# MoE combine path: residual staged in DRAM, expert outputs scattered with accumulate-add, sums reloaded into x

A Trainium2 kernel in raw Bass, reviewed for correctness before it was run.

## The reference

~~~python
import math
import jax
import jax.numpy as jnp
from jax import lax
import numpy as np
D_MODEL = 2048
BATCH = 1
SEQ = 256
DEPTH = 2
CHUNK = 64
Q_BLOCK = 128
HEAD_DIM = 128
N_HEADS = D_MODEL // HEAD_DIM
H_SB = N_HEADS // 3
H_FOX = N_HEADS // 3
H_DIFF = N_HEADS - H_SB - H_FOX
MIX_WIDTH = N_HEADS * HEAD_DIM
DIFF_HALF = HEAD_DIM // 2
N_IN = 3 * MIX_WIDTH + H_FOX
N_EXPERTS = 16
N_GROUPS = 4
EXPERTS_PER_GROUP = N_EXPERTS // N_GROUPS
TOP_K = 2
D_EXPERT = D_MODEL // 4
EPS = 1e-6
kernel_name = 'hybrid_diff_sb_fox_groupmoe_trunk'
def _split_points():
    wa, wb, wc = H_DIFF * HEAD_DIM, H_SB * HEAD_DIM, H_FOX * HEAD_DIM
    widths = [wa, wa, wa, wb, wb, wb, wc, wc, wc]
    pts, acc = [], 0
    for w in widths:
        acc += w
        pts.append(acc)
    return pts
def rms_norm(x, g):
    xf = x.astype(jnp.float32)
    y = xf * lax.rsqrt(jnp.mean(xf * xf, axis=-1, keepdims=True) + EPS)
    return (y * g.astype(jnp.float32)).astype(x.dtype)
def to_heads(t, n_heads, d):
    b, s, _ = t.shape
    return t.reshape(b, s, n_heads, d).transpose(0, 2, 1, 3)
def from_heads(t):
    b, h, s, d = t.shape
    return t.transpose(0, 2, 1, 3).reshape(b, s, h * d)
def _to_blocks(t):
    b, h, s = t.shape[:3]
    t = t.reshape((b, h, s // Q_BLOCK, Q_BLOCK) + t.shape[3:])
    return jnp.moveaxis(t, 2, 0)
def _from_blocks(o):
    o = jnp.moveaxis(o, 0, 2)
    b, h, nb, qb, d = o.shape
    return o.reshape(b, h, nb * qb, d)
def diff_attention(q1, q2, k1, k2, v, lam, slopes):
    seq = k1.shape[2]
    kpos = jnp.arange(seq)
    scale = DIFF_HALF ** -0.5
    def block(args):
        q1b, q2b, start = args
        qpos = start + jnp.arange(Q_BLOCK)
        allowed = (kpos[None, :] // CHUNK) <= (qpos[:, None] // CHUNK)
        dist = jnp.abs(qpos[:, None] - kpos[None, :]).astype(jnp.float32)
        bias = jnp.where(allowed[None], -slopes[:, None, None] * dist[None], -jnp.inf)
        s1 = jnp.einsum('bhqd,bhkd->bhqk', q1b, k1).astype(jnp.float32) * scale + bias
        s2 = jnp.einsum('bhqd,bhkd->bhqk', q2b, k2).astype(jnp.float32) * scale + bias
        w = jax.nn.softmax(s1, axis=-1) - lam * jax.nn.softmax(s2, axis=-1)
        return jnp.einsum('bhqk,bhkd->bhqd', w.astype(v.dtype), v)
    starts = jnp.arange(seq // Q_BLOCK) * Q_BLOCK
    return _from_blocks(lax.map(block, (_to_blocks(q1), _to_blocks(q2), starts)))
def stick_breaking_attention(q, k, v):
    seq = k.shape[2]
    kpos = jnp.arange(seq)
    scale = HEAD_DIM ** -0.5
    def block(args):
        qb, start = args
        qpos = start + jnp.arange(Q_BLOCK)
        strict = kpos[None, :] < qpos[:, None]
        z = jnp.einsum('bhqd,bhkd->bhqk', qb, k).astype(jnp.float32) * scale
        log_keep = jnp.where(strict, jax.nn.log_sigmoid(-z), 0.0)
        between = lax.cumsum(log_keep, axis=3, reverse=True) - log_keep
        a = jnp.where(strict, jnp.exp(jax.nn.log_sigmoid(z) + between), 0.0)
        return jnp.einsum('bhqk,bhkd->bhqd', a.astype(v.dtype), v)
    starts = jnp.arange(seq // Q_BLOCK) * Q_BLOCK
    return _from_blocks(lax.map(block, (_to_blocks(q), starts)))
def forgetting_attention(q, k, v, dcum):
    seq = k.shape[2]
    kpos = jnp.arange(seq)
    scale = HEAD_DIM ** -0.5
    def block(args):
        qb, dq, start = args
        qpos = start + jnp.arange(Q_BLOCK)
        causal = kpos[None, :] <= qpos[:, None]
        logits = jnp.einsum('bhqd,bhkd->bhqk', qb, k).astype(jnp.float32) * scale
        logits = logits + dq[..., :, None] - dcum[:, :, None, :]
        logits = jnp.where(causal, logits, -jnp.inf)
        p = jax.nn.softmax(logits, axis=-1)
        return jnp.einsum('bhqk,bhkd->bhqd', p.astype(v.dtype), v)
    starts = jnp.arange(seq // Q_BLOCK) * Q_BLOCK
    return _from_blocks(lax.map(block, (_to_blocks(q), _to_blocks(dcum), starts)))
def moe_ffn(h, w_router, router_bias, wg, wu, wd):
    b, s, d = h.shape
    t = h.reshape(b * s, d)
    scores = jax.nn.sigmoid((t @ w_router).astype(jnp.float32))
    sel = scores + router_bias.astype(jnp.float32)
    grp = sel.reshape(-1, N_GROUPS, EXPERTS_PER_GROUP)
    group_score = lax.top_k(grp, TOP_K)[0].sum(-1)
    best_group = jnp.argmax(group_score, axis=-1)
    in_group = (jnp.arange(N_EXPERTS) // EXPERTS_PER_GROUP)[None, :] == best_group[:, None]
    _, idx = lax.top_k(jnp.where(in_group, sel, -jnp.inf), TOP_K)
    gate = jnp.take_along_axis(scores, idx, axis=-1)
    gate = gate / jnp.sum(gate, axis=-1, keepdims=True)
    combine = jnp.sum(jax.nn.one_hot(idx, N_EXPERTS, dtype=jnp.float32) * gate[..., None], axis=1)
    hg = jnp.einsum('nd,edf->nef', t, wg)
    hu = jnp.einsum('nd,edf->nef', t, wu)
    act = jax.nn.silu(hg) * hu * combine[:, :, None].astype(t.dtype)
    out = jnp.einsum('nef,efd->nd', act, wd)
    return out.reshape(b, s, d)
def setup_inputs(seed: int = 0) -> dict:
    key = jax.random.key(seed)
    ks = jax.random.split(key, 24)
    f32 = jnp.float32
    nrm = lambda k, shape, sc: jax.random.normal(k, shape, f32) * sc
    gain = lambda k, shape: 1.0 + 0.02 * jax.random.normal(k, shape, f32)
    res_scale = (2.0 * DEPTH) ** -0.5
    return {
        'x': jax.random.normal(ks[0], (BATCH, SEQ, D_MODEL), f32),
        'attn_norm': gain(ks[1], (DEPTH, D_MODEL)),
        'w_in': nrm(ks[2], (DEPTH, D_MODEL, N_IN), D_MODEL ** -0.5),
        'b_forget': jax.random.uniform(ks[3], (DEPTH, H_FOX), f32, 1.0, 6.0),
        'qnorm_diff': gain(ks[4], (DEPTH, DIFF_HALF)),
        'knorm_diff': gain(ks[5], (DEPTH, DIFF_HALF)),
        'lam_q1': nrm(ks[6], (DEPTH, DIFF_HALF), 0.1),
        'lam_k1': nrm(ks[7], (DEPTH, DIFF_HALF), 0.1),
        'lam_q2': nrm(ks[8], (DEPTH, DIFF_HALF), 0.1),
        'lam_k2': nrm(ks[9], (DEPTH, DIFF_HALF), 0.1),
        'subln_diff': gain(ks[10], (DEPTH, HEAD_DIM)),
        'onorm_sb': gain(ks[11], (DEPTH, HEAD_DIM)),
        'qnorm_fox': gain(ks[12], (DEPTH, HEAD_DIM)),
        'knorm_fox': gain(ks[13], (DEPTH, HEAD_DIM)),
        'onorm_fox': gain(ks[14], (DEPTH, HEAD_DIM)),
        'w_out': nrm(ks[15], (DEPTH, MIX_WIDTH, D_MODEL), MIX_WIDTH ** -0.5 * res_scale),
        'ffn_norm': gain(ks[16], (DEPTH, D_MODEL)),
        'w_router': nrm(ks[17], (D_MODEL, N_EXPERTS), D_MODEL ** -0.5),
        'router_bias': nrm(ks[18], (N_EXPERTS,), 0.01),
        'w_gate': nrm(ks[19], (DEPTH, N_EXPERTS, D_MODEL, D_EXPERT), D_MODEL ** -0.5),
        'w_up': nrm(ks[20], (DEPTH, N_EXPERTS, D_MODEL, D_EXPERT), D_MODEL ** -0.5),
        'w_down': nrm(ks[21], (DEPTH, N_EXPERTS, D_EXPERT, D_MODEL), D_EXPERT ** -0.5 * res_scale),
    }
def reference(x, attn_norm, w_in, b_forget, qnorm_diff, knorm_diff, lam_q1, lam_k1, lam_q2, lam_k2,
              subln_diff, onorm_sb, qnorm_fox, knorm_fox, onorm_fox, w_out, ffn_norm,
              w_router, router_bias, w_gate, w_up, w_down):
    b, s, _ = x.shape
    slopes = jnp.exp2(-8.0 * jnp.arange(1, H_DIFF + 1, dtype=jnp.float32) / H_DIFF)
    pts = _split_points()
    for l in range(DEPTH):
        xn = rms_norm(x, attn_norm[l])
        proj = xn @ w_in[l]
        qa, ka, va, qb, kb, vb, qc, kc, vc, fc = jnp.split(proj, pts, axis=-1)
        qa = rms_norm(qa.reshape(b, s, H_DIFF, 2, DIFF_HALF).transpose(0, 2, 1, 3, 4), qnorm_diff[l])
        ka = rms_norm(ka.reshape(b, s, H_DIFF, 2, DIFF_HALF).transpose(0, 2, 1, 3, 4), knorm_diff[l])
        lam_init = 0.8 - 0.6 * math.exp(-0.3 * l)
        lam = (jnp.exp(jnp.sum(lam_q1[l].astype(jnp.float32) * lam_k1[l].astype(jnp.float32)))
               - jnp.exp(jnp.sum(lam_q2[l].astype(jnp.float32) * lam_k2[l].astype(jnp.float32)))
               + lam_init)
        oa = diff_attention(qa[..., 0, :], qa[..., 1, :], ka[..., 0, :], ka[..., 1, :],
                            to_heads(va, H_DIFF, HEAD_DIM), lam, slopes)
        oa = rms_norm(oa, subln_diff[l]) * (1.0 - lam_init)
        ob = stick_breaking_attention(to_heads(qb, H_SB, HEAD_DIM), to_heads(kb, H_SB, HEAD_DIM),
                                      to_heads(vb, H_SB, HEAD_DIM))
        ob = rms_norm(ob, onorm_sb[l])
        log_f = jax.nn.log_sigmoid((fc + b_forget[l]).astype(jnp.float32))
        dcum = jnp.cumsum(log_f, axis=1).transpose(0, 2, 1)
        oc = forgetting_attention(rms_norm(to_heads(qc, H_FOX, HEAD_DIM), qnorm_fox[l]),
                                  rms_norm(to_heads(kc, H_FOX, HEAD_DIM), knorm_fox[l]),
                                  to_heads(vc, H_FOX, HEAD_DIM), dcum)
        oc = rms_norm(oc, onorm_fox[l])
        mixed = jnp.concatenate([from_heads(oa), from_heads(ob), from_heads(oc)], axis=-1)
        x = x + mixed @ w_out[l]
        x = x + moe_ffn(rms_norm(x, ffn_norm[l]), w_router, router_bias, w_gate[l], w_up[l], w_down[l])
    return x
_drawn_inputs = setup_inputs
def setup_inputs(seed=0):
    import zlib
    import numpy as np
    out = dict(_drawn_inputs(seed))
    spreads = {}
    factors = {}
    for name, (base, spread) in spreads.items():
        noise = np.random.default_rng([zlib.crc32(name.encode()), seed]).standard_normal(out[name].shape)
        drawn = base * np.exp(spread * noise) if base else spread * noise
        out[name] = jnp.asarray(drawn.astype(out[name].dtype))
    for name, factor in factors.items():
        out[name] = (out[name] * factor).astype(out[name].dtype)
    return out
~~~

## The kernel before

This version passed the check below.

Parts that the change does not touch are left out, as marked.

~~~python
from contextlib import ExitStack, contextmanager
import numpy as np
import concourse.bass as bass
from concourse import mybir
F32 = mybir.dt.float32
F32R = mybir.dt.float32r
I32 = mybir.dt.int32
U32 = mybir.dt.uint32
ALU = mybir.AluOpType
ACT = mybir.ActivationFunctionType
AX = mybir.AxisListType.X
P = 128
D, SEQ, DEPTH = 2048, 256, 2
NT = SEQ // P
NC = D // P
HD = 128
NH = D // HD
HB = HC = NH // 3
HA = NH - HB - HC
WIN = 3 * D
FPAD = HC + 1
NE, NG, F = 16, 4, D // 4
EG = NE // NG
EPS = 1e-6
SLOTS = P // 2
STACK = 2 * SLOTS
BIG = 1e30
NOWHERE = 1048576.0
COLS = 512
UNIT = 4 * COLS
HALF = UNIT // 2
PART = 2 * D * F // (P * UNIT)
IN_UNITS = WIN * D // (P * UNIT)
OUT_UNITS = D * D // (P * UNIT)
EXP_UNITS = 3 * D * F // (P * UNIT)
NBLOCKS = (IN_UNITS + OUT_UNITS) // 4
RAW = 4
DEEP = 8
CUT = 4
DEEP_CUT = 6
QA, KA, VA = 0, HA * HD, 2 * HA * HD
QB, KB, VB = 3 * HA * HD, (3 * HA + HB) * HD, (3 * HA + 2 * HB) * HD
QC = 3 * (HA + HB) * HD
KC, VC = QC + HC * HD, QC + 2 * HC * HD
HEADS = [(g, i) for i in range(HA) for g in "abc" if i < {"a": HA, "b": HB, "c": HC}[g]]
QKV = {"a": (QA, KA, VA), "b": (QB, KB, VB), "c": (QC, KC, VC)}
MIX = {"a": 0, "b": HA, "c": HA + HB}
KIND = [g for g, _ in HEADS]
NORM_AT = [sum({"a": 4, "b": 0, "c": 2}[g] for g in KIND[:i]) for i in range(NH + 1)]
NORMS = NORM_AT[NH]
LATE = NH - 8
Q_AT = [3 * HD * i if i < LATE else 3 * HD * LATE + 2 * HD * (i - LATE) for i in range(NH)]
K_AT = [q + HD for q in Q_AT]
V_AT = [3 * HD * i + 2 * HD if i < LATE else 3 * HD * LATE + HD * (2 * (NH - LATE) + i - LATE) for i in range(NH)]
SPAN = P + SEQ
ROWS = (slice(0, P), slice(P, SPAN))
SM = {}
# ... lines 58 to 62 left out
SMALL = _at
CN = {}
# ... lines 65 to 70 left out
CONST = _at
IN_HALVES, OUT_HALVES = 2 * IN_UNITS, 2 * OUT_UNITS
HALVES = IN_HALVES + OUT_HALVES
LEAD = CUT - 1
QK_BLOCK = [((V_AT[i] if i < LATE else K_AT[i]) + HD - 1) // COLS for i in range(NH)]
NORMED = {j: [i for i in range(NH) if QK_BLOCK[i] == j and KIND[i] != "b"] for j in range(IN_UNITS // 4 - 1)}
TURN = dict(zip((19, 23, 28, 31, 36, 43, 51, 55, 60, 63, 67, 71, 75, 78, 84, 87), range(NH)))
BEGIN = {i: n for n, i in TURN.items()}
LATE_OUTPUT = (89, 90, 91, 92, 96, 96, 97, 97)
# ... lines 80 to 87 left out
SCORE = steps_at(1)
SOFT = steps_at(2)
EXPS = steps_at(3)
WEIGH = steps_at(4)
MIDDLE = steps_at({"a": 5, "b": 6, "c": 5})
BACK = steps_at({"a": 6, "b": 8, "c": 6})
SUMMED = steps_at(7)
STICK = steps_at(9)
OUTPUT = steps_at({"a": 6, "b": 9, "c": 6}, 0)
OUT = steps_at({"a": 7, "b": 10, "c": 7}, 1)
PAIR = {39: (0, 2), 68: (2, 4), 92: (4, 5), 96: (5, 6), 99: (6, 8)}
MIXED = {91: (0,), 92: (1,), 93: (2,), 94: (3,), 97: (4,), 98: (5,), 100: (6, 7)}
MIX_BANK = (0, 1, 0, 1, 2, 3, 2, 3)
XT = {"mid": {PART + 3: 0, 2 * PART: 1}, "first": {2: 0, PART: 1}, "last": {}}
XT_MOVE = {f: {h + DEEP_CUT + 1: g for h, g in at.items()} for f, at in XT.items()}
FIRST = 2
TABLES = 12
EARLY = 6
PLAN = {"first": "g" * PART + "u" * PART, "mid": "gggguuggddggdduudduudduu",
        "last": "g" * PART + "dd" + "u" * PART + "dddddd", "end": "d" * PART}
GATED_AT = {kind: PLAN[kind].rindex("g") for kind in ("first", "mid", "last")}
GATE_OUT = {"first": GATED_AT["first"] + DEEP_CUT, "mid": GATED_AT["mid"] + DEEP_CUT, "last": GATED_AT["last"] + 4}
GATE_SIGMOID = {"first": GATE_OUT["first"] + 1, "mid": GATE_OUT["mid"] + 2, "last": GATE_OUT["last"] + 2}
GATE_SILU = {"first": GATE_OUT["first"] + 2, "mid": GATE_OUT["mid"] + 4, "last": GATE_OUT["last"] + 2}
GATE_TURN = {"first": GATED_AT["first"] + 2, "mid": GATED_AT["mid"] + 2, "last": GATE_OUT["last"] - 1}
UP_OUT = DEEP_CUT - 1
UP_TURN = 1
UP_DONE = PLAN["last"].rindex("u")
LAST_UP_OUT = UP_DONE + 2
LAST_UP_TURN = UP_DONE + 1
LAST_GATED = UP_DONE + 3
LAST_ACT = UP_DONE + 5
LAST = NE - 2
END_BANK = (0, 1, 6, 7)
JOIN_BANK = (4, 2, 0, 6)
STORE = {PLAN["mid"].rindex("d") + DEEP_CUT - 3 * PART + k: n for n, k in enumerate((0, 1, 3, 5))}
# ... lines 124 to 127 left out
def shape_constants():
# ... lines 129 to 141 left out
    put("causal", np.where(j <= i, 0.0, -BIG))
    put("slot", np.arange(SLOTS)[None, :])
    put("fold", i % SLOTS == np.arange(SLOTS)[None, :])
    put("token", 2 * (np.arange(P)[:, None] + P * np.arange(NT)[None, :]) - NOWHERE)
    put("gcode", np.tile(NG - np.arange(NG), NT)[None, :])
    put("ecode", np.tile(NE - np.arange(NE), NT)[None, :])
    return t
FIXED = {
    "gain_landed": (16, 0), "small_landed": (32, 0), "rows_stored": (16 * NT, 0),
    "raw_landed5": (0, 2 * NE * EXP_UNITS), "raw_landed7": (0, 2 * NE * EXP_UNITS), "picks_filled": (32, 0), "picks_landed0": (0, 16 * NT), "picks_landed1": (0, 16 * NT), "last_out": (0, 4),
    "joined": (0, 4), "x_ready": (2 * NT, 0), "x_cols": (4, 4), "sq_ready": (HA + HC, 0), "gains_ready": (1, 0), "rows_squared": (2, 0),
    "rows_ready": (NT, 0), "rows_gained": (1, 0), "root_ready": (1, 0), "gain_free": (1, 0), "t_banked": (3 * NC // 2, 0), "t_hi": (3 * NC // 2, 0),
    "t_lo": (3 * NC // 2, 0), "qk_ready": (IN_UNITS // 4 - 1, 0), "f_hi": (1, 0), "f_lo": (1, 0), "f_banked": (1, 0), "f_ready": (1, 0),
    "f_log": (1, 0), "logf_ready": (1, 0), "lam_dots": (1, 0), "lam_exp": (1, 0), "d_banked": (1, 0),
    "d_ready": (1, 0), "d_turned": (1, 0), "dT_ready": (1, 0),
    "qk_banked": (NH, 0), "qkT_ready": (NH, 0), "s_banked": (NH, 0), "z_ready": (HB, 0),
    "soft_ready": (HB, 0), "keep_ready": (HB, 0), "sum_ready": (HB, 0), "a_ready": (HB, 0),
# ... lines 159 to 166 left out
class Tally:
# ... lines 168 to 177 left out
    def due(self, k, n=1):
# ... lines 179 to 191 left out
        return value
    def fence(self):
        self.e.sem_inc(self.sems["fence"], 1)
    def by(self, k, n):
        return self.due(k, n - self.n.get(k, 0))
    def ahead(self, k, n):
        value = self.due(k, n)
        self.n[k] -= n
# ... lines 200 to 242 left out
            for k in self.n:
                if k not in self.reg:
                    assert self.n[k] - before.get(k, 0) in (0, FIXED[k][1]), (k, self.n[k])
                    self.n[k] = before.get(k, 0)
            e.reg_add(self.rounds, self.rounds, 1)
def trunk(nc, x_in, in_units, forget_w, out_units, expert_units, norms, small_in, const_in, router_in,
          rows_dram, picks_dram, out):
    with ExitStack() as ctx:
        def sb(name, shape, dt=F32):
            return ctx.enter_context(nc.sbuf_tensor(name, shape, dt))
        def sem(name):
            return ctx.enter_context(nc.semaphore(name))
        bank = [ctx.enter_context(nc.psum_tensor(f"bank{i}", [P, COLS], F32)) for i in range(8)]
# ... lines 256 to 275 left out
        dcum = sb("dcum", [P, NT, HC])
        ndcT = sb("ndcT", [HC, SEQ])
        lam = sb("lam", [P, 4])
        rx = sb("rx", [P, NT])
        gains = sb("gains", [P, 2, NC])
        inv_sum = sb("inv_sum", [P, HC, NT])
        out_stat = sb("out_stat", [P, 3, NT, NH])
        in_round = sb("in_round", [P, 2, NT])
        more = sb("more", [1, 2])
        again = sb("again", [1, 1], I32)
        tok_at = sb("tok_at", [P, NE, 1], U32)
        put_at = sb("put_at", [P, NE, 1], U32)
        turned_qk = qkT[:, :, :, :].rearrange("p a b n -> p (a b n)")
        def table(at, width, form=None, **sizes):
            ap = turned_qk[:, at:at + width]
            return ap.rearrange(form, **sizes) if form else ap
        route = table(0, 8 * NT * NE, "p (k t n) -> p k t n", k=8, t=NT)
        pairs = table(256, 6 * NT * NG, "p (g n) -> p g n", n=6)
        few = table(304, 6 * NT * NG, "p (k g) -> p k g", k=6)
# ... lines 295 to 304 left out
        strict = const[:, CN["before"][0]:CN["before2"][1]]
        score = wide[:, 0:4 * SPAN].rearrange("p (a b n) -> p a b n", a=2, b=2)
        chosen = wide[:, :].rearrange("p (t n s) -> p t n s", t=NT, n=NE)
        router_raw = rows[:, 0, 0:NC * NE].rearrange("p (c n) -> p c n", c=NC)
        spare = proj[:, :, :].rearrange("p t n -> p (t n)")
        ring = [raw[:, j, :] for j in range(RAW)] + [spare[:, j * UNIT:(j + 1) * UNIT] for j in range(DEEP - RAW)]
        gathered = [spare[:, 4 * D + b * HALF:4 * D + (b + 1) * HALF] for b in range(2)]
        picked = [spare[:, 4 * D:5 * D], spare[:, 5 * D:6 * D], rows[:, 0, :], wide[:, :]]
        last_rows = rows[SLOTS:STACK, 1, :]
        back = [table(192, P), table(852, P)]
        spare_cut = xl[:, :, :].rearrange("p (k c) n -> p k (c n)", k=4)
        high = [wh[:, j, :] for j in range(CUT)] + [spare_cut[:, j, :] for j in range(2)]
        low = [wl[:, j, :] for j in range(CUT)] + [spare_cut[:, 2 + j, :] for j in range(2)]
        squared = [spare[:, (4 + t) * D:(5 + t) * D] for t in range(NT)]
        expert_out = [rows[:, 0, b * HALF:(b + 1) * HALF] for b in range(2)]
        stacked = [xh[:, b * (NC // 2):(b + 1) * (NC // 2), :].rearrange("p c (k n) -> p (c k) n", n=STACK)
                   for b in range(2)]
# ... lines 322 to 336 left out
        S = {n: sem(n) for n in (
# ... lines 338 to 352 left out
        def _(e):
# ... lines 354 to 356 left out
            for t in range(NT):
                e.dma_start(x[:, t, :], x_in[t * P:(t + 1) * P, :]).then_inc(S["x_landed"], 16)
            e.dma_start(const[:, late:CONST], const_in[:, late:CONST]).then_inc(S["const_landed"], 16)
            t_ = tally(e, counted=("lo_ready", "proj_free"))
            def load(units, at, slots=RAW, behind=RAW):
                for j in range(slots):
                    e.wait_ge(S["lo_ready"], t_.due("lo_ready", 2) + 2 * (DEEP - (behind if j < RAW else slots)))
                    e.dma_start(ring[j], units[bass.ds(at + j, 1)].rearrange("o p n -> (o p) n"))\
                        .then_inc(S[f"raw_landed{j}"], 16)
            for layer in t_.layers():
                with t_.loop(e.Fori(0, IN_UNITS // RAW)) as i:
                    load(in_units, layer * IN_UNITS + i * RAW)
                with t_.loop(e.Fori(0, OUT_UNITS // RAW)) as i:
                    load(out_units, layer * OUT_UNITS + i * RAW)
                e.wait_ge(S["proj_free"], t_.due("proj_free"))
                t_.fence()
                with t_.one_round():
                    load(expert_units, layer * (NE * EXP_UNITS), DEEP)
                    with t_.loop(e.Fori(1, NE * EXP_UNITS // DEEP)) as i:
                        load(expert_units, layer * (NE * EXP_UNITS) + i * DEEP, DEEP, DEEP)
                    t_.decide()
                    e.wait_ge(S["picks_landed1"], t_.due("picks_landed1", 16 * NT))
                    t_.fence()
            for j in range(4):
                e.wait_ge(S["x_cols"], t_.due("x_cols") + 4 * DEPTH)
                for t in range(NT):
                    c = slice(j * COLS, (j + 1) * COLS)
                    e.dma_start(out[t * P:(t + 1) * P, c], x[:, t, c]).then_inc(S["out_stored"], 16)
            e.wait_ge(S["out_stored"], 16 * 4 * NT)
        @block.gpsimd
        def _(e):
            t_ = tally(e, start={"out_ready": 1},
                       counted=("xt_banked", "out_ready", "scattered0", "scattered1"))
            for layer in t_.layers():
                e.dma_start(small[:, :], small_in[bass.ds(layer, 1)].rearrange("o p n -> (o p) n"))\
                    .then_inc(S["small_landed"], 16)
                e.dma_start(fcr[:, :, :], forget_w[bass.ds(layer, 1)].rearrange("o p c n -> (o p) c n"))\
                    .then_inc(S["small_landed"], 16)
                e.wait_ge(S["dT_ready"], t_.due("dT_ready"))
                t_.fence()
                for k in range(2):
                    e.dma_start(picks_dram[k * SEQ:(k + 1) * SEQ, :], x_in).then_inc(S["picks_filled"], 16)
                e.wait_ge(S["gain_free"], t_.due("gain_free"))
                t_.fence()
                e.dma_start(wide[:, :], norms[bass.ds(layer, 1)].to_broadcast([P, D]))\
                    .then_inc(S["gain_landed"], 16)
                for t in range(NT):
                    e.wait_ge(S["rows_ready"], t_.due("rows_ready"))
                    t_.fence()
                    e.dma_start(rows_dram[t * P:(t + 1) * P, :], rows[:, t, :]).then_inc(S["rows_stored"], 16)
                e.wait_ge(S["rows_stored"], t_.due("rows_stored", 16 * NT))
                e.wait_ge(S["picks_filled"], t_.due("picks_filled", 32))
                t_.fence()
                def gather(k):
                    e.indirect_dma_start(gathered[k % 2], None, rows_dram.rearrange("r (h n) -> (r h) n", h=2),
                                         bass.IndirectOffsetOnAxis(ap=tok_at[:, k % NE, :], axis=0),
                                         bounds_check=2 * SEQ - 1, oob_is_err=False)\
                        .then_inc(S[f"gather_landed{k % 2}"], 16)
                def scatter(k):
                    e.wait_ge(S["out_ready"], t_.due("out_ready"))
                    t_.fence()
                    e.indirect_dma_start(picks_dram.rearrange("r (h n) -> (r h) n", h=2),
                                         bass.IndirectOffsetOnAxis(ap=put_at[:, k, :], axis=0),
                                         expert_out[k % 2], None,
                                         bounds_check=4 * SEQ - 1, oob_is_err=False)\
                        .then_inc(S[f"scattered{k % 2}"], 16)
                def freed(k):
                    e.wait_ge(S[f"scattered{k % 2}"], t_.due(f"scattered{k % 2}", 16))
                    t_.fence()
                    e.sem_inc(S["out_free"], 1)
                with t_.one_round():
# ... lines 428 to 431 left out
                    for k in range(NE + 1):
# ... lines 433 to 439 left out
                            gather(k + 2)
                        if k >= 3:
                            freed(k - 3)
                        if 2 <= k < LAST + 2:
                            scatter(k - 2)
                    t_.decide()
                    for k in range(2 * NT):
                        if k % NT == 0:
                            slot = f"raw_landed{DEEP - 3 + k}"
                            e.wait_ge(S[slot], t_.due(slot, 16 * NE * EXP_UNITS // DEEP))
                            t_.fence()
                        e.dma_start(picked[k], picks_dram[k * P:(k + 1) * P, :])\
                            .then_inc(S[f"picks_landed{k // NT}"], 16)
                    for k in range(2):
                        e.wait_ge(S[f"picks_landed{k}"], t_.due(f"picks_landed{k}", 16 * NT))
                    e.wait_ge(S["out_ready"], t_.due("out_ready", NE - LAST))
        @block.scalar
        def _(e):
            act_ = nc.scalar.activation
            t_ = tally(e, start={"block_out": 2}, counted=(
                "cut_free", "block_out", *(f"raw_landed{j}" for j in range(DEEP)),
                "xt_banked", "gate_turned", "act_ready", "out_free", "act_done"))
            normed = [i for j in sorted(NORMED) for i in NORMED[j]]
            def cut(h, slots=RAW, first=0):
                j = (first + h // 2) % slots
                if h % 2 == 0:
                    e.wait_ge(S[f"raw_landed{j}"], t_.due(f"raw_landed{j}", 16))
                e.wait_ge(S["cut_free"], t_.due("cut_free"))
                act_(wh[:, h % CUT, :], ring[j][:, h % 2 * HALF:(h % 2 + 1) * HALF], ACT.Copy)\
                    .then_inc(S["hi_ready"], 1)
            def part_cut(h, at, kind):
                j = (at + h // 2) % DEEP
                if h % 2 == 0:
                    e.wait_ge(S[f"raw_landed{j}"], t_.due(f"raw_landed{j}", 16))
                e.wait_ge(S["cut_free"], t_.due("cut_free"))
                act_(high[part_slot(h, kind)], ring[j][:, h % 2 * HALF:(h % 2 + 1) * HALF], ACT.Copy)\
# ... lines 476 to 480 left out
            def normal_rows(t):
                act_(rows[:, t, :], rows[:, t, :], ACT.Copy, scale=stat[:, 2, t, 0:1]).then_inc(S["rows_ready"], 1)
            def turned_hi(g, gain, m):
                e.wait_ge(S["t_banked"], t_.due("t_banked"))
# ... lines 485 to 496 left out
            for layer in t_.layers():
# ... lines 498 to 569 left out
                def during(n):
                    if n in (5, 6):
                        if n == 5:
                            e.wait_ge(S["x_ready"], t_.due("x_ready", NT))
                        ins = square_rows(slice(0, D), 0, (n - 5,))
                        if n == 6:
# ... lines 576 to 588 left out
                    if n == 20:
                        e.wait_ge(S["d_turned"], t_.due("d_turned"))
                        act_(ndcT[:, :], bank[6][0:HC, 0:SEQ], ACT.Copy, scale=-1.0).then_inc(S["dT_ready"], 1)
                    for i in OUT.get(n, ()):
                        output(i)
# ... lines 594 to 622 left out
                e.wait_ge(S["block_out"], t_.by("block_out", NBLOCKS))
                e.wait_ge(S["x_ready"], t_.due("x_ready", NT))
                square_rows(slice(D - COLS, D), 0).then_inc(S["rows_squared"], 1)
                for g in range(6, 8):
                    turned_hi(g, layer_gain(1), 4 + g % 4)
                e.wait_ge(S["r_summed"], t_.due("r_summed"))
                act_(route[:, 0, :, :], route[:, 0, :, :], ACT.Exp, scale=-1.0).then_inc(S["r_exp"], 1)
                e.wait_ge(S["root_ready"], t_.due("root_ready"))
                e.wait_ge(S["rows_gained"], t_.due("rows_gained"))
# ... lines 632 to 636 left out
                def half_done(n, h):
                    e.wait_ge(S["cut_free"], t_.ahead("cut_free", n + DEEP_CUT - h))
                def gate_out():
                    act_(wide_act, bank[0][:, :], ACT.Copy).then_inc(S["gate_out"], 1)
# ... lines 641 to 645 left out
                def act_hi(places=(STACK, 0), to=actT):
# ... lines 647 to 649 left out
                    ins.then_inc(S["act_hi"], 1)
                def store(b, k, n, joined=False):
                    if k == 0:
                        e.wait_ge(S["out_free"], t_.due("out_free"))
# ... lines 654 to 660 left out
                def last_store(k):
                    if k == 0:
                        e.wait_ge(S["out_free"], t_.due("out_free"))
                    act_(last_rows[:, k * COLS:(k + 1) * COLS], bank[END_BANK[k]][SLOTS:STACK, :], ACT.Copy,
                         scale=last_weight[SLOTS:STACK, 2:3]).then_inc(S["last_out"], 1)
                def step(b, k, kind, stores=True):
                    at = 0 if kind == "first" or b == 1 else 4
# ... lines 668 to 691 left out
                with t_.one_round():
# ... lines 693 to 708 left out
                    t_.due("cut_free", DEEP_CUT - CUT)
                    e.wait_ge(S["last_out"], t_.due("last_out", 4))
                    e.sem_inc(S["out_ready"], 1)
        @block.tensor
        def _(e):
# ... lines 714 to 808 left out
            def output(i):
                at, w = V_AT[i], weights[i]
                if i in (LATE, LATE + 4):
                    e.wait_ge(S["block_out"], t_.ahead("block_out", 1))
                if KIND[i] == "b":
                    at_least("aT_ready", KIND[:i + 1].count("b"))
# ... lines 815 to 844 left out
            def up_half(b, m, h, j):
# ... lines 846 to 852 left out
                last.then_inc(S["cut_free"], 1)
            def down_half(h, j, end=False):
                if h == 0:
                    if not end:
# ... lines 857 to 885 left out
            def join():
                for j in range(4):
                    e.wait_ge(S["last_out"], t_.due("last_out"))
                    for t in range(NT):
                        last = mm(bank[JOIN_BANK[j] + t][:, :], back[t],
# ... lines 891 to 893 left out
            def step(b, kind):
# ... lines 895 to 908 left out
                if kind != "last":
                    e.wait_ge(S["xt_lo"], t_.ahead("xt_lo", 1))
            e.sem_inc(S["cut_free"], CUT)
            e.wait_ge(S["start_landed"], 32)
            e.wait_ge(S["router_ready"], 2)
            for layer in t_.layers():
# ... lines 915 to 936 left out
                def next_rows(h):
                    if h >= 4:
                        at_least("t_lo", NC + h - 3)
                    if h == 4:
                        e.wait_ge(S["block_out"], t_.ahead("block_out", 1))
                    if h < 6:
                        turn_group(x, h, 4 + h % 4)
                    if h >= 4:
                        route_rows(h - 4)
                for g in range(NC // 2):
                    if g % 2 == 0:
                        e.wait_ge(S["x_cols"], t_.due("x_cols"))
                    if g == 2:
                        e.wait_ge(S["x_cols"], t_.ahead("x_cols", 2))
                    if g >= 4:
                        at_least("t_lo", g - 3)
# ... lines 953 to 955 left out
                for n in range(4, HALVES):
# ... lines 957 to 970 left out
                    for g in MIXED.get(n, ()):
                        at_least("mix_scaled", g + 1)
                        if g in (0, 4):
                            e.wait_ge(S["block_out"], t_.ahead("block_out", 1))
                        if g >= 2:
                            at_least("t_lo", NC // 2 + g - 1)
                        turn_group(rows, g, MIX_BANK[g])
                    if n >= HALVES - 8:
                        next_rows(n - HALVES + 8)
                e.wait_ge(S["x_ready"], t_.due("x_ready", 2 * NT))
                for g in range(6, 8):
                    turn_group(x, g, 4 + g % 4)
# ... lines 983 to 995 left out
                with t_.one_round():
                    e.sem_inc(S["cut_free"], DEEP_CUT - CUT)
                    e.wait_ge(S["out_ready"], t_.ahead("out_ready", 1))
                    list_slots(range(FIRST))
                    list_slots(range(FIRST, EARLY))
# ... lines 1001 to 1003 left out
                    e.wait_ge(S["xt_lo"], t_.due("xt_lo"))
                    e.wait_ge(S["xt_lo"], t_.ahead("xt_lo", 1))
                    step(0, "first")
                    with t_.loop(e.Fori(0, NE // 2 - 1)):
# ... lines 1008 to 1015 left out
        def _(e):
# ... lines 1017 to 1066 left out
            def mix_gain(c):
                return sml("go" + KIND[c])
            def scaled_heads(ap, r, n):
                view = ap.rearrange("p (h n) -> p h n", h=n)
                width = view.shape[2]
# ... lines 1072 to 1090 left out
            for layer in t_.layers():
# ... lines 1092 to 1268 left out
                def during(n):
# ... lines 1270 to 1273 left out
                    if n == 7:
                        e.wait_ge(S["x_ready"], t_.due("x_ready", NT))
                        e.wait_ge(S["rows_squared"], t_.due("rows_squared"))
                        inverse_root(stat, 0, 1, {D: (0, 1)}, rx[:, :].unsqueeze(2))
# ... lines 1278 to 1326 left out
                e.sem_inc(S["root_ready"], 1)
                e.wait_ge(S["x_ready"], t_.due("x_ready", NT))
                R = lambda k: route[:, k, :, :]
                G = lambda k: route[:, k, :, :].rearrange("p t (g n) -> p (t g) n", n=EG)
                def over(ap, n):
                    return ap.unsqueeze(2).to_broadcast([P, ap.shape[1], n])
                e.wait_ge(S["r_banked"], t_.due("r_banked"))
# ... lines 1334 to 1355 left out
                e.wait_ge(S["dve_done"], t_.due("dve_done"))
                v.tensor_reduce(few[:, 0, :], pairs[:, :, :], AX, ALU.max).then_inc(S["dve_done"], 1)
                e.wait_ge(S["dve_done"], t_.due("dve_done"))
                by = lambda k: few[:, k, :].rearrange("p (t g) -> p t g", t=NT)
                v.tensor_reduce(few[:, 1, 0:NT], by(0), AX, ALU.max).then_inc(S["dve_done"], 1)
                e.wait_ge(S["dve_done"], t_.due("dve_done"))
                v.tensor_tensor(by(2), by(0), over(few[:, 1, 0:NT], NG), ALU.is_ge).then_inc(S["dve_done"], 1)
                e.wait_ge(S["dve_done"], t_.due("dve_done"))
                v.tensor_tensor(few[:, 2, :], few[:, 2, :], cst("gcode"), ALU.mult).then_inc(S["dve_done"], 1)
                e.wait_ge(S["dve_done"], t_.due("dve_done"))
                v.tensor_reduce(few[:, 3, 0:NT], by(2), AX, ALU.max).then_inc(S["dve_done"], 1)
                e.wait_ge(S["dve_done"], t_.due("dve_done"))
                v.tensor_tensor(by(2), by(2), over(few[:, 3, 0:NT], NG), ALU.is_equal).then_inc(S["dve_done"], 1)
# ... lines 1369 to 1374 left out
                for k in (4, 5):
                    v.tensor_reduce(few[:, 4, 0:NT], R(2), AX, ALU.max).then_inc(S["dve_done"], 1)
                    e.wait_ge(S["dve_done"], t_.due("dve_done"))
                    v.tensor_tensor(R(3), R(2), over(few[:, 4, 0:NT], NE), ALU.is_ge).then_inc(S["dve_done"], 1)
                    e.wait_ge(S["dve_done"], t_.due("dve_done"))
                    v.tensor_tensor(R(3), R(3), ecode, ALU.mult).then_inc(S["dve_done"], 1)
                    e.wait_ge(S["dve_done"], t_.due("dve_done"))
                    v.tensor_reduce(few[:, 5, 0:NT], R(3), AX, ALU.max).then_inc(S["dve_done"], 1)
                    e.wait_ge(S["dve_done"], t_.due("dve_done"))
                    v.tensor_tensor(R(k), R(3), over(few[:, 5, 0:NT], NE), ALU.is_equal).then_inc(S["dve_done"], 1)
# ... lines 1385 to 1392 left out
                e.wait_ge(S["dve_done"], t_.due("dve_done"))
                v.tensor_reduce(few[:, 4, 0:NT], R(6), AX, ALU.add).then_inc(S["dve_done"], 1)
                e.wait_ge(S["dve_done"], t_.due("dve_done"))
                v.reciprocal(few[:, 5, 0:NT], few[:, 4, 0:NT]).then_inc(S["dve_done"], 1)
                e.wait_ge(S["dve_done"], t_.due("dve_done"))
                token = over(cst("token"), NE)
                v.tensor_copy(info[:, :, :, 0], token)
                v.scalar_tensor_tensor(out=info[:, :, :, 1], in0=R(5), scalar=float(2 * SEQ), in1=token,
                                       op0=ALU.mult, op1=ALU.add)
                v.tensor_copy(info[:, :, :, 3], token)
                v.tensor_tensor(info[:, :, :, 2], R(6), over(few[:, 5, 0:NT], NE), ALU.mult)\
                    .then_inc(S["dve_done"], 1)
                e.wait_ge(S["dve_done"], t_.due("dve_done"))
                layer_gains(bass.ds((layer + 1) * (2 * NC) + CN["gains"][0], 2 * NC))
                e.wait_ge(S["rank_banked"], t_.due("rank_banked"))
                v.scalar_tensor_tensor(out=R(3),
# ... lines 1409 to 1438 left out
                def tables(a, b):
                    e.wait_ge(S["slot_banked"], t_.due("slot_banked"))
                    found = bank[2 if b <= FIRST else 4][0:SLOTS, 4 * a:4 * b].rearrange("p (n k) -> p n k", k=4)
                    c = min(b, LAST)
                    v.tensor_copy(slots[0:SLOTS, a:b, :], found)
                    for side in range(2):
                        s = slice(side * SLOTS, (side + 1) * SLOTS)
                        if b == NE:
                            v.tensor_scalar(tok_at[s, LAST:NE, 0], found[:, LAST - a:NE - a, 0], NOWHERE + side,
                                            2.0 * SEQ - 1.0, ALU.add, ALU.min)
                        v.tensor_scalar(put_at[s, a:c, 0], found[:, 0:c - a, 1], NOWHERE + side, None, ALU.add)
                        ins = v.tensor_scalar(tok_at[s, a:c, 0], found[:, 0:c - a, 0], NOWHERE + side, None, ALU.add)
                    ins.then_inc(S["tables_ready"], 1)
                    e.wait_ge(S["tables_ready"], t_.due("tables_ready"))
                def last_tables():
                    for t in range(NT):
                        v.tensor_copy(back[t], bank[4][:, (1 + t) * P:(2 + t) * P])
                    v.tensor_copy(last_weight[SLOTS:STACK, :], bank[4][SLOTS:STACK, 4 * NE:4 * NE + 4])
                    place = route[:, 3, :, :].unsqueeze(1).to_broadcast([P, 2, NT, NE])
                    inside = route[:, 0:2, :, :]
                    v.scalar_tensor_tensor(out=inside, in0=place, scalar=0.0, in1=route[:, 4:6, :, :],
                                           op0=ALU.is_ge, op1=ALU.mult).then_inc(S["dve_done"], 1)
                    e.wait_ge(S["dve_done"], t_.due("dve_done"))
                    v.scalar_tensor_tensor(out=inside, in0=place, scalar=float(SLOTS), in1=inside,
                                           op0=ALU.is_lt, op1=ALU.mult).then_inc(S["dve_done"], 1)
                    e.wait_ge(S["dve_done"], t_.due("dve_done"))
                    v.tensor_reduce(in_round[:, :, :], inside[:, :, :, 0:LAST], AX, ALU.add)\
                        .then_inc(S["dve_done"], 1)
                    e.wait_ge(S["dve_done"], t_.due("dve_done"))
                def add_picks(k):
                    e.wait_ge(S[f"picks_landed{k}"], t_.due(f"picks_landed{k}", 16 * NT))
                    for t in range(NT):
                        v.scalar_tensor_tensor(out=x[:, t, :], in0=picked[NT * k + t],
                                               scalar=in_round[:, k, t:t + 1], in1=x[:, t, :],
                                               op0=ALU.mult, op1=ALU.add).then_inc(S["dve_done"], 1)
                def add_last(j):
                    e.wait_ge(S["joined"], t_.due("joined"))
                    c = slice(j * COLS, (j + 1) * COLS)
                    for t in range(NT):
                        ins = v.tensor_tensor(x[:, t, c], bank[JOIN_BANK[j] + t][:, :], x[:, t, c], ALU.add)
                    ins.then_inc(S["x_cols"], 1)
                def ask_again():
                    e.wait_ge(S["again_read"], t_.due("again_read", 4))
                    v.tensor_scalar(left[:, :], left[:, :], -float(SLOTS), None, ALU.add).then_inc(S["dve_done"], 1)
                    e.wait_ge(S["dve_done"], t_.due("dve_done"))
                    v.tensor_reduce(more[0:1, 0:1], left[0:1, :], AX, ALU.max).then_inc(S["dve_done"], 1)
                    e.wait_ge(S["dve_done"], t_.due("dve_done"))
                    v.tensor_scalar(again[0:1, 0:1], more[0:1, 0:1], 0.0, None, ALU.is_gt)\
                        .then_inc(S["again_ready"], 1)
                    v.tensor_scalar(R(3), R(3), -float(SLOTS), None, ALU.add).then_inc(S["dve_done"], 1)
                    e.wait_ge(S["dve_done"], t_.due("dve_done"))
                def step(b, kind):
# ... lines 1491 to 1512 left out
                with t_.one_round():
# ... lines 1514 to 1519 left out
                        step(1, "mid")
                        step(0, "mid")
                    step(1, "last")
                    t_.decide()
                    for h in range(PART):
                        part_cut(h, 4, "end")
                    add_picks(0)
                    e.wait_ge(S["dve_done"], t_.due("dve_done", NT))
                    add_picks(1)
                    e.wait_ge(S["dve_done"], t_.due("dve_done", NT))
                    for j in range(4):
                        add_last(j)
                    e.wait_ge(S["x_cols"], t_.due("x_cols", 0) + 12)
                    e.sem_inc(S["out_free"], NE - LAST)
                e.sem_inc(S["x_ready"], NT)
_INS = ("x", "in_units", "forget_w", "out_units", "expert_units", "norms", "small", "const", "router")
def kernel(x, attn_norm, w_in, b_forget, qnorm_diff, knorm_diff, lam_q1, lam_k1, lam_q2, lam_k2,
# ... lines 1537 to 1565 left out
    for name, a, times in (("gqa", qnorm_diff, 2), ("gka", knorm_diff, 2), ("gqc", qnorm_fox, 1),
                           ("gkc", knorm_fox, 1), ("goa", subln_diff, 1), ("gob", onorm_sb, 1),
                           ("goc", onorm_fox, 1)):
        put(name, np.tile(np.asarray(a), (1, times))[:, :, None])
# ... lines 1570 to 1582 left out
        w_router.reshape(NC, P, NE).transpose(1, 0, 2))))
    arrays = {f"in_{k}": np.ascontiguousarray(a) for k, a in arrays.items()}
    nc = bacc.Bacc("TRN2", target_bir_lowering=False, num_devices=1)
    args = [nc.dram_tensor(k, a.shape, mybir.dt.from_np(a.dtype), kind="ExternalInput").ap()
            for k, a in arrays.items()]
    rows_dram = nc.dram_tensor("expert_rows", (SEQ, D), F32, kind="Internal").ap()
    picks_dram = nc.dram_tensor("picks", (2 * SEQ, D), F32, kind="Internal").ap()
    out = nc.dram_tensor("out_rows", (SEQ, D), F32, kind="ExternalOutput").ap()
    trunk(nc, *args, rows_dram, picks_dram, out)
    r = run(nc, [arrays], core_ids=[0])
    return r.results[0]["out_rows"].reshape(1, SEQ, D)
~~~

## The change

The old path scattered each expert's output rows to one DRAM slot per token and pick, read both pick arrays back, and added them to x on VectorE under a round mask. The new path stores x into a DRAM buffer `sums` at the start of every round and lets the indirect scatter add expert rows straight into it. The finished rows are then loaded back into x. This drops the second index table, the round masks, the placeholder fill of the pick buffer and four wide vector adds; the last two experts still join through PSUM.

~~~diff
--- before.py
+++ after.py
@@ -147,9 +147,9 @@
     put("ecode", np.tile(NE - np.arange(NE), NT)[None, :])
     return t
 FIXED = {
     "gain_landed": (16, 0), "small_landed": (32, 0), "rows_stored": (16 * NT, 0),
-    "raw_landed5": (0, 2 * NE * EXP_UNITS), "raw_landed7": (0, 2 * NE * EXP_UNITS), "picks_filled": (32, 0), "picks_landed0": (0, 16 * NT), "picks_landed1": (0, 16 * NT), "last_out": (0, 4),
+    "raw_landed5": (0, 2 * NE * EXP_UNITS), "raw_landed7": (0, 2 * NE * EXP_UNITS), "x_stored": (0, 16 * NT), "sums_landed": (0, 16 * NT), "last_out": (0, 4),
     "joined": (0, 4), "x_ready": (2 * NT, 0), "x_cols": (4, 4), "sq_ready": (HA + HC, 0), "gains_ready": (1, 0), "rows_squared": (2, 0),
     "rows_ready": (NT, 0), "rows_gained": (1, 0), "root_ready": (1, 0), "gain_free": (1, 0), "t_banked": (3 * NC // 2, 0), "t_hi": (3 * NC // 2, 0),
     "t_lo": (3 * NC // 2, 0), "qk_ready": (IN_UNITS // 4 - 1, 0), "f_hi": (1, 0), "f_lo": (1, 0), "f_banked": (1, 0), "f_ready": (1, 0),
     "f_log": (1, 0), "logf_ready": (1, 0), "lam_dots": (1, 0), "lam_exp": (1, 0), "d_banked": (1, 0),
@@ -245,9 +245,9 @@
                     assert self.n[k] - before.get(k, 0) in (0, FIXED[k][1]), (k, self.n[k])
                     self.n[k] = before.get(k, 0)
             e.reg_add(self.rounds, self.rounds, 1)
 def trunk(nc, x_in, in_units, forget_w, out_units, expert_units, norms, small_in, const_in, router_in,
-          rows_dram, picks_dram, out):
+          rows_dram, sums_dram, out):
     with ExitStack() as ctx:
         def sb(name, shape, dt=F32):
             return ctx.enter_context(nc.sbuf_tensor(name, shape, dt))
         def sem(name):
@@ -279,13 +279,11 @@
         rx = sb("rx", [P, NT])
         gains = sb("gains", [P, 2, NC])
         inv_sum = sb("inv_sum", [P, HC, NT])
         out_stat = sb("out_stat", [P, 3, NT, NH])
-        in_round = sb("in_round", [P, 2, NT])
         more = sb("more", [1, 2])
         again = sb("again", [1, 1], I32)
         tok_at = sb("tok_at", [P, NE, 1], U32)
-        put_at = sb("put_at", [P, NE, 1], U32)
         turned_qk = qkT[:, :, :, :].rearrange("p a b n -> p (a b n)")
         def table(at, width, form=None, **sizes):
             ap = turned_qk[:, at:at + width]
             return ap.rearrange(form, **sizes) if form else ap
@@ -308,9 +306,8 @@
         router_raw = rows[:, 0, 0:NC * NE].rearrange("p (c n) -> p c n", c=NC)
         spare = proj[:, :, :].rearrange("p t n -> p (t n)")
         ring = [raw[:, j, :] for j in range(RAW)] + [spare[:, j * UNIT:(j + 1) * UNIT] for j in range(DEEP - RAW)]
         gathered = [spare[:, 4 * D + b * HALF:4 * D + (b + 1) * HALF] for b in range(2)]
-        picked = [spare[:, 4 * D:5 * D], spare[:, 5 * D:6 * D], rows[:, 0, :], wide[:, :]]
         last_rows = rows[SLOTS:STACK, 1, :]
         back = [table(192, P), table(852, P)]
         spare_cut = xl[:, :, :].rearrange("p (k c) n -> p k (c n)", k=4)
         high = [wh[:, j, :] for j in range(CUT)] + [spare_cut[:, j, :] for j in range(2)]
@@ -371,12 +368,16 @@
                 e.wait_ge(S["proj_free"], t_.due("proj_free"))
                 t_.fence()
                 with t_.one_round():
                     load(expert_units, layer * (NE * EXP_UNITS), DEEP)
+                    e.wait_ge(S["x_cols"], t_.ahead("x_cols", 0) + 8)
+                    e.wait_ge(S["x_ready"], t_.ahead("x_ready", 2 * NT))
+                    for t in range(NT):
+                        e.dma_start(sums_dram[t * P:(t + 1) * P, :], x[:, t, :]).then_inc(S["x_stored"], 16)
                     with t_.loop(e.Fori(1, NE * EXP_UNITS // DEEP)) as i:
                         load(expert_units, layer * (NE * EXP_UNITS) + i * DEEP, DEEP, DEEP)
                     t_.decide()
-                    e.wait_ge(S["picks_landed1"], t_.due("picks_landed1", 16 * NT))
+                    e.wait_ge(S["sums_landed"], t_.due("sums_landed", 16 * NT))
                     t_.fence()
             for j in range(4):
                 e.wait_ge(S["x_cols"], t_.due("x_cols") + 4 * DEPTH)
                 for t in range(NT):
@@ -391,12 +392,8 @@
                 e.dma_start(small[:, :], small_in[bass.ds(layer, 1)].rearrange("o p n -> (o p) n"))\
                     .then_inc(S["small_landed"], 16)
                 e.dma_start(fcr[:, :, :], forget_w[bass.ds(layer, 1)].rearrange("o p c n -> (o p) c n"))\
                     .then_inc(S["small_landed"], 16)
-                e.wait_ge(S["dT_ready"], t_.due("dT_ready"))
-                t_.fence()
-                for k in range(2):
-                    e.dma_start(picks_dram[k * SEQ:(k + 1) * SEQ, :], x_in).then_inc(S["picks_filled"], 16)
                 e.wait_ge(S["gain_free"], t_.due("gain_free"))
                 t_.fence()
                 e.dma_start(wide[:, :], norms[bass.ds(layer, 1)].to_broadcast([P, D]))\
                     .then_inc(S["gain_landed"], 16)
@@ -404,22 +401,23 @@
                     e.wait_ge(S["rows_ready"], t_.due("rows_ready"))
                     t_.fence()
                     e.dma_start(rows_dram[t * P:(t + 1) * P, :], rows[:, t, :]).then_inc(S["rows_stored"], 16)
                 e.wait_ge(S["rows_stored"], t_.due("rows_stored", 16 * NT))
-                e.wait_ge(S["picks_filled"], t_.due("picks_filled", 32))
                 t_.fence()
                 def gather(k):
                     e.indirect_dma_start(gathered[k % 2], None, rows_dram.rearrange("r (h n) -> (r h) n", h=2),
                                          bass.IndirectOffsetOnAxis(ap=tok_at[:, k % NE, :], axis=0),
                                          bounds_check=2 * SEQ - 1, oob_is_err=False)\
                         .then_inc(S[f"gather_landed{k % 2}"], 16)
                 def scatter(k):
                     e.wait_ge(S["out_ready"], t_.due("out_ready"))
+                    if k == 0:
+                        e.wait_ge(S["x_stored"], t_.due("x_stored", 16 * NT))
                     t_.fence()
-                    e.indirect_dma_start(picks_dram.rearrange("r (h n) -> (r h) n", h=2),
-                                         bass.IndirectOffsetOnAxis(ap=put_at[:, k, :], axis=0),
+                    e.indirect_dma_start(sums_dram.rearrange("r (h n) -> (r h) n", h=2),
+                                         bass.IndirectOffsetOnAxis(ap=tok_at[:, k, :], axis=0),
                                          expert_out[k % 2], None,
-                                         bounds_check=4 * SEQ - 1, oob_is_err=False)\
+                                         bounds_check=2 * SEQ - 1, oob_is_err=False, compute_op=ALU.add)\
                         .then_inc(S[f"scattered{k % 2}"], 16)
                 def freed(k):
                     e.wait_ge(S[f"scattered{k % 2}"], t_.due(f"scattered{k % 2}", 16))
                     t_.fence()
@@ -442,17 +440,14 @@
                             freed(k - 3)
                         if 2 <= k < LAST + 2:
                             scatter(k - 2)
                     t_.decide()
-                    for k in range(2 * NT):
-                        if k % NT == 0:
-                            slot = f"raw_landed{DEEP - 3 + k}"
-                            e.wait_ge(S[slot], t_.due(slot, 16 * NE * EXP_UNITS // DEEP))
-                            t_.fence()
-                        e.dma_start(picked[k], picks_dram[k * P:(k + 1) * P, :])\
-                            .then_inc(S[f"picks_landed{k // NT}"], 16)
-                    for k in range(2):
-                        e.wait_ge(S[f"picks_landed{k}"], t_.due(f"picks_landed{k}", 16 * NT))
+                    slot = f"raw_landed{DEEP - 3}"
+                    e.wait_ge(S[slot], t_.due(slot, 16 * NE * EXP_UNITS // DEEP))
+                    t_.fence()
+                    for t in range(NT):
+                        e.dma_start(x[:, t, :], sums_dram[t * P:(t + 1) * P, :]).then_inc(S["sums_landed"], 16)
+                    e.wait_ge(S["sums_landed"], t_.due("sums_landed", 16 * NT))
                     e.wait_ge(S["out_ready"], t_.due("out_ready", NE - LAST))
         @block.scalar
         def _(e):
             act_ = nc.scalar.activation
@@ -1396,10 +1391,9 @@
                 v.reciprocal(few[:, 5, 0:NT], few[:, 4, 0:NT]).then_inc(S["dve_done"], 1)
                 e.wait_ge(S["dve_done"], t_.due("dve_done"))
                 token = over(cst("token"), NE)
                 v.tensor_copy(info[:, :, :, 0], token)
-                v.scalar_tensor_tensor(out=info[:, :, :, 1], in0=R(5), scalar=float(2 * SEQ), in1=token,
-                                       op0=ALU.mult, op1=ALU.add)
+                v.tensor_copy(info[:, :, :, 1], token)
                 v.tensor_copy(info[:, :, :, 3], token)
                 v.tensor_tensor(info[:, :, :, 2], R(6), over(few[:, 5, 0:NT], NE), ALU.mult)\
                     .then_inc(S["dve_done"], 1)
                 e.wait_ge(S["dve_done"], t_.due("dve_done"))
@@ -1445,33 +1439,15 @@
                         s = slice(side * SLOTS, (side + 1) * SLOTS)
                         if b == NE:
                             v.tensor_scalar(tok_at[s, LAST:NE, 0], found[:, LAST - a:NE - a, 0], NOWHERE + side,
                                             2.0 * SEQ - 1.0, ALU.add, ALU.min)
-                        v.tensor_scalar(put_at[s, a:c, 0], found[:, 0:c - a, 1], NOWHERE + side, None, ALU.add)
                         ins = v.tensor_scalar(tok_at[s, a:c, 0], found[:, 0:c - a, 0], NOWHERE + side, None, ALU.add)
                     ins.then_inc(S["tables_ready"], 1)
                     e.wait_ge(S["tables_ready"], t_.due("tables_ready"))
                 def last_tables():
                     for t in range(NT):
                         v.tensor_copy(back[t], bank[4][:, (1 + t) * P:(2 + t) * P])
                     v.tensor_copy(last_weight[SLOTS:STACK, :], bank[4][SLOTS:STACK, 4 * NE:4 * NE + 4])
-                    place = route[:, 3, :, :].unsqueeze(1).to_broadcast([P, 2, NT, NE])
-                    inside = route[:, 0:2, :, :]
-                    v.scalar_tensor_tensor(out=inside, in0=place, scalar=0.0, in1=route[:, 4:6, :, :],
-                                           op0=ALU.is_ge, op1=ALU.mult).then_inc(S["dve_done"], 1)
-                    e.wait_ge(S["dve_done"], t_.due("dve_done"))
-                    v.scalar_tensor_tensor(out=inside, in0=place, scalar=float(SLOTS), in1=inside,
-                                           op0=ALU.is_lt, op1=ALU.mult).then_inc(S["dve_done"], 1)
-                    e.wait_ge(S["dve_done"], t_.due("dve_done"))
-                    v.tensor_reduce(in_round[:, :, :], inside[:, :, :, 0:LAST], AX, ALU.add)\
-                        .then_inc(S["dve_done"], 1)
-                    e.wait_ge(S["dve_done"], t_.due("dve_done"))
-                def add_picks(k):
-                    e.wait_ge(S[f"picks_landed{k}"], t_.due(f"picks_landed{k}", 16 * NT))
-                    for t in range(NT):
-                        v.scalar_tensor_tensor(out=x[:, t, :], in0=picked[NT * k + t],
-                                               scalar=in_round[:, k, t:t + 1], in1=x[:, t, :],
-                                               op0=ALU.mult, op1=ALU.add).then_inc(S["dve_done"], 1)
                 def add_last(j):
                     e.wait_ge(S["joined"], t_.due("joined"))
                     c = slice(j * COLS, (j + 1) * COLS)
                     for t in range(NT):
@@ -1522,12 +1498,9 @@
                     step(1, "last")
                     t_.decide()
                     for h in range(PART):
                         part_cut(h, 4, "end")
-                    add_picks(0)
-                    e.wait_ge(S["dve_done"], t_.due("dve_done", NT))
-                    add_picks(1)
-                    e.wait_ge(S["dve_done"], t_.due("dve_done", NT))
+                    e.wait_ge(S["sums_landed"], t_.due("sums_landed", 16 * NT))
                     for j in range(4):
                         add_last(j)
                     e.wait_ge(S["x_cols"], t_.due("x_cols", 0) + 12)
                     e.sem_inc(S["out_free"], NE - LAST)
@@ -1585,9 +1558,9 @@
     nc = bacc.Bacc("TRN2", target_bir_lowering=False, num_devices=1)
     args = [nc.dram_tensor(k, a.shape, mybir.dt.from_np(a.dtype), kind="ExternalInput").ap()
             for k, a in arrays.items()]
     rows_dram = nc.dram_tensor("expert_rows", (SEQ, D), F32, kind="Internal").ap()
-    picks_dram = nc.dram_tensor("picks", (2 * SEQ, D), F32, kind="Internal").ap()
+    sums_dram = nc.dram_tensor("sums", (SEQ, D), F32, kind="Internal").ap()
     out = nc.dram_tensor("out_rows", (SEQ, D), F32, kind="ExternalOutput").ap()
-    trunk(nc, *args, rows_dram, picks_dram, out)
+    trunk(nc, *args, rows_dram, sums_dram, out)
     r = run(nc, [arrays], core_ids=[0])
     return r.results[0]["out_rows"].reshape(1, SEQ, D)
~~~

## The check

The check is the build for the chip, then a run in the instruction-level simulator with its race detector on. The run must end, and the outputs must be finite and agree with the reference within bounds. The ways it can end:

A. it passes
B. a data race: two accesses to the same memory (SBUF, PSUM or DRAM) that nothing orders, a PSUM bank conflict among them
C. a semaphore race: a wait that different increments can meet, or an increment or clear that is not ordered with a wait and can change what the wait sees
D. deadlock or hang: instructions wait on each other for ever, whether the build finds the cycle, the simulator stops, or the run times out
E. NaN or inf turns up in an output or on the way
F. wrong values: finite, but they differ from the reference by more than the check allows
G. a read of memory that was never written or still holds another tile's data, or an access out of bounds
H. the build refuses the kernel: no space, an operand or instruction that the hardware rules do not allow, or a check of the builder such as low-precision accumulation
I. the chip stops the program with an error

## The review, before the run

**Accumulating scatters against each other.** A token's two experts may be neighbours, and the DMA page of the Trainium skill says an accumulate loses updates if another access to the same bytes overlaps it. Trip k of the gpsimd loop runs `freed(k - 3)` and then `scatter(k - 2)`. So scatter 0 issues at k=2; at k=3 its 16 increments are awaited before scatter 1. The loop issues scatters 0..13 and frees 0..13 by k=16. They are fully serialised and all landed before the reload.

**Indices.** `tok_at` holds 2·token+side, the same half-row view the gather uses. Within one expert, tokens are distinct and the two sides differ, so no destination repeats. Empty slots hold 1048576+side, beyond `bounds_check=2 * SEQ - 1` = 511, and are skipped. The clamp with `ALU.min` touches only columns `LAST:NE`, which are never scattered.

**Seeding `sums`.** Two DMAs store all 256 rows and give `x_stored` 32. `scatter(0)` waits for 16·NT = 32 once per round, matching FIXED `(0, 16 * NT)`. No unwritten DRAM is read.

**When sync stores x.** `x_cols` advances 4 per layer and 4 per round with 4 at the start. Vector's own `+ 12` after `add_last` fits this. Therefore `+ 8` is the level before this round's `add_last`. In a second round the base has grown by 4, so the wait covers the previous `add_last`. `ahead("x_ready", 2 * NT)` is the mid-layer level that TensorE also awaits. Both `ahead` calls leave the tally unchanged, so the round assert sees 0.

**Deadlock.** Sync now blocks between the first eight expert units and the rest. The mid-layer x needs only in/out units, which are loaded earlier, so nothing before `x_ready` needs expert unit 8. The reload waits for `raw_landed5`: 16·192/8 = 384, equal to FIXED 2·16·12. VectorE finishes its end `part_cut` calls before waiting for `sums_landed`.

**Overwriting x.** The gpsimd reload follows the sync read through `x_stored`. TensorE's transposes and the VectorE/ScalarE reads precede routing, `rows_ready` and the expert outputs gpsimd has already awaited. `add_last` follows `sums_landed`.

**Reuse across rounds and layers.** Sync waits for `sums_landed` (32) before it can store to `sums` again. VectorE waits for it before rewriting `tok_at`, and that DMA follows every scatter. `out_free` increments from gpsimd still precede VectorE's `sem_inc`.

**Removed pieces.** The `dT_ready` wait only held back the old fill; `gain_free` still protects `wide`. The three `dve_done` pairs in `last_tables` and the 2·NT in `add_picks` vanish with their waits, so the count stays balanced. The copies into `back` and `last_weight` never had their own increment and still rely on later in-order VectorE increments. `picked` no longer aliases `rows`, `wide` and the gather buffers, which removes hazards.

**Numerics.** Only the fp32 addition order changes. Weights are already applied in the stores, and rows with no scatter keep x.

**Engine rules.** Accumulate is allowed on the gpsimd queue only, and that is where it is issued.

**Least trust.** The sync store of x deserves it, with two counted waits feeding a DMA that seeds every sum. Next come two unseen matters: the semaphore list, which must derive from FIXED to include `x_stored` and `sums_landed`, and the builder's acceptance of `compute_op` together with `oob_is_err=False`. The visible ordering closes the rest.

A 79%, B 6%, C 2%, D 3%, E 1%, F 3%, G 1%, H 4%, I 1%.

Forecast: A

## The result

The version passed the check. It also gave the right result on a Trainium2 chip.

## Why

**Accumulates do not overlap.** Two experts that own the same token both add into the same half-rows of `sums_dram`. The Trainium skill's page "DMA: Bandwidth & Descriptors" says that an accumulate reads its destination and writes it later, so another write landing in between is lost. It prescribes a wait on the earlier DMA's semaphore.

The gpsimd loop supplies that wait, and the change did not touch it. With `LAST` = 14, `scatter(0)` issues at k=2. At k=3, `freed(0)` waits for 16 increments of `scattered0`, and only then does `scatter(1)` issue. This runs to `scatter(13)` at k=15 and `freed(13)` at k=16. In the old version each token and pick had its own row, so the serial order mattered less. Putting `scatter(k - 2)` before `freed(k - 3)` would have let two accumulates meet. Not run.

**The seed is in place first.** The sync engine stores x with 2 DMAs, giving `x_stored` 2·16 = 32. `scatter` waits `t_.due("x_stored", 16 * NT)` = 32 under `if k == 0`. An add that reached DRAM before the plain store would be overwritten. Not run.

**The seed is the right x.** Sync waits on `x_ready` at the level TensorE awaits with `t_.due("x_ready", 2 * NT)`. It also waits on `x_cols` at `+ 8`, where VectorE expects `+ 12` after its four `add_last` calls. The two differ by the four increments of one round, so in a second round the store would follow the previous round's `add_last`. Both sync waits use `ahead`, which takes its count back (`self.n[k] -= n`), so the round's assert sees a difference of 0.

**Indices.** `tok_at` now serves gather and scatter. Occupied slots hold 2·token + side, at most 2·255 + 1 = 511. Empty slots hold 1048576 + side and fail `bounds_check=2 * SEQ - 1`. Only columns `LAST:NE` are clamped to 511 with `ALU.min`, and scatters stop at column 13. A scatter of column 14 would have sent its empty slots to half-row 511, a repeated destination. Not run.

**Reload and reuse.** `freed(13)` precedes the loads into `x[:, t, :]`. VectorE waits `sums_landed` at 32 before `add_last`, and sync waits for it before it can store into `sums_dram` again. The old store's read of x ended before the first scatter.

**No cycle.** In sync's code order the eight-unit load comes first, then the two waits, then the remaining loads. The x those waits need comes from the in and out units, issued earlier in the same queue. The reload's wait on `raw_landed5` asks for 24 loads × 16 = 384, which is 2·16·12 in `FIXED`. VectorE runs its end `part_cut` calls before waiting for `sums_landed`.

**Numerics.** Output rows are weighted before the scatter, as before. Only the order of fp32 additions differs, and the check's bounds held.

**Not settled.** Whether the test data ever needed a second round (more than 64 tokens on one expert) is not shown, so the round-two waits rest on reading. The body of `due` and the increments that first raise `x_cols` are left out, so the absolute `x_cols` levels rest on consistency between lines and on the pass. `last_tables` now has no increment of its own; its copies into `back` and `last_weight` rely on later VectorE increments. The race detector's pass says they are ordered.

## On a chip

A simulator pass alone does not show that accumulating DMAs keep every addition on silicon: the skill's DMA page says overlapping ones can lose additions on trn2, and nothing shown says whether the simulator models that. The `freed` wait before each next `scatter` removes the overlap, and the Trainium2 run gave the right result for this data; other routings, a second round among them, are not shown to have run.

## The review in hindsight

The forecast was right. The deciding step was counting the gpsimd trips: "at k=3 its 16 increments are awaited before scatter 1". That closed the hazard of two accumulates meeting on one row, by lines the diff carries as unchanged context. Checking that only columns `LAST:NE` are clamped closed the repeated-destination case.

One claim was firmer than its support. "`x_cols` advances 4 per layer and 4 per round with 4 at the start" takes the starting 4 as known, though no printed line sets it. The agreement of `+ 8`, `+ 12` and the final `+ 4 * DEPTH` makes it likely.

The remark that the copies into `back` "still rely on later in-order VectorE increments" passed over a change. The removed lines in `last_tables` had held the next increments after those copies, on `dve_done`, which the printed lines await on VectorE alone; the increment that releases the copies to other engines is not printed. That did no harm, but it deserved a place among the unsettled matters.

## What to carry to other kernels

When a scatter to private rows becomes an accumulate into shared rows, recheck the order between successive scatters: count the trips and find the full completion wait between each pair, because overlapping accumulates can lose additions on trn2. Check that the plain store seeding the destination is awaited before the first accumulate, and that the reload follows the last one. When one index table takes over a second use, look for clamped or placeholder entries that are harmless to a gather but would repeat a destination in a scatter.
